# A change to a kernel

A Trainium2 kernel in raw Bass. Each change is traced through the code before it is run; then its result is given, and at the end why.

## The inputs

From the reference program:

~~~python
D_MODEL = 1024
BATCH = 1
SEQ = 256
DEPTH = 2
GRID_W = 64
CTX_LEN = 256
N_MIXERS = 3
MIX_CONV = 0
MIX_ATTN = 1
MIX_MLSTM = 2
NORM_EPS = 1e-6
FFN_HIDDEN = 2816
CONV_WIDTH = 3
ATTN_HEAD_DIM = 128
ATTN_Q_HEADS = D_MODEL // ATTN_HEAD_DIM
ATTN_KV_HEADS = 2
ATTN_GROUP = ATTN_Q_HEADS // ATTN_KV_HEADS
ATTN_Q_DIM = ATTN_Q_HEADS * ATTN_HEAD_DIM
ATTN_KV_DIM = ATTN_KV_HEADS * ATTN_HEAD_DIM
ATTN_QKV_DIM = ATTN_Q_DIM + 2 * ATTN_KV_DIM
Q_BLOCK = 128
ROPE_THETA = 10000.0
MLSTM_HEADS = 4
MLSTM_DV = D_MODEL // MLSTM_HEADS
MLSTM_DK = MLSTM_DV // 2
MLSTM_CHUNK = 64
MLSTM_KD = MLSTM_HEADS * MLSTM_DK
MLSTM_N_GATES = 4 * MLSTM_HEADS
MLSTM_KVG_DIM = MLSTM_KD + D_MODEL + MLSTM_N_GATES
MLSTM_IN_DIM = MLSTM_KVG_DIM + MLSTM_KD + D_MODEL
N_MEM = 256
D_MIX = D_MODEL
SB_HEADS = 8
SB_HEAD_DIM = (D_MIX // 2) // SB_HEADS
SB_WIDTH = SB_HEADS * SB_HEAD_DIM
SB_BLOCK = 128
RET_HEADS = 4
RET_HEAD_DIM = (D_MIX // 2) // RET_HEADS
RET_WIDTH = RET_HEADS * RET_HEAD_DIM
def setup_inputs(seed=0):
    out = dict(first_inputs(seed))
    for name, value in second_inputs(seed + 1).items():
        if name != "x":
            out[name + "_2"] = value
    return out
def setup_inputs(seed=0):
    import zlib
    import numpy as np
    out = dict(_drawn_inputs(seed))
    spreads = {}
    factors = {'attn_q_g': 6.551,
     'attn_k_g': 6.704,
     'mix_norm_2': 3.548,
     'sb_norm_2': 4.801,
     'ret_norm_2': 5.603,
     'xa_norm_2': 8.0,
     'mem_norm_2': 7.642,
     'peer_norm_2': 8.139,
     'final_norm_2': 32.161}
    for name, (base, spread) in spreads.items():
        noise = np.random.default_rng([zlib.crc32(name.encode()), seed]).standard_normal(out[name].shape)
        drawn = base * np.exp(spread * noise) if base else spread * noise
        out[name] = jnp.asarray(drawn.astype(out[name].dtype))
    for name, factor in factors.items():
        out[name] = (out[name] * factor).astype(out[name].dtype)
    return out
~~~

## The kernel

This version passes the check below. Parts that the changes do not touch are left out, as marked.

~~~python
from contextlib import ExitStack, contextmanager
import numpy as np
P = 128
D = 1024
KD = D // P
TOK = 256
F = 2816
KF = F // P
SLOTS = 4
MOD_UNITS = 144
MOD_TILE = [3, 0, 4, 5, 1, 6, 2, 7]
MOD_BY_PE, MOD_BY_DVE = (1, 4, 6), (0, 2, 3, 5, 7)
# ... lines 13 to 15 left out
UNIT = 1024
UNITS_1 = 4 * (2 * KF + 2 * KD * 2) + 24 + 8 + 12 + 8
UNITS_ROUTED = 28 + 8 + 8 + 16 + 8 + 16 + 4
UNITS_2 = UNITS_ROUTED + 2 * 128
# ... lines 20 to 24 left out
SBH, SBD = 8, 64
RH = 4
XH = 4
PH, PK, NK = 8, 16, 128
SPAN = 384
CTX, LAT = slice(0, TOK), slice(TOK, 2 * TOK)
ROUTING, SPREAD, TRIP = NK // 4, 4, 12
GROUPS = TOK // SPREAD
TRIPS, TRIP_GROUPS = (NK - ROUTING) // TRIP, TRIP * 2 // 3
# ... lines 34 to 40 stand in the diff
UNITS_H = 28
CONSTS = ["ident", "ones", "iota", "zeros"]
CONST_COLS = P * len(CONSTS) + 1
MIX_CONSTS = ["ones64", "tri", "causal", "turn_ret"]
MIX_COLS = P * len(MIX_CONSTS) + 2 * TOK + RH * SPAN
# ... lines 46 to 69 stand in the diff
def tile_out(c):
    return c + 1 + 2 * sum(c >= tiles.stop for tiles in QUERY_TILES)
def scores_out(u, s):
    return query_tiles(u).stop + 2 * u + s + 1
# ... lines 74 to 87 left out
def repeat(eng, trips, tallies, per):
    start = {t.name: t.n for t in tallies}
    with eng.Fori(0, trips) as i:
        for t in tallies:
            if per.get(t.name):
                t.loops.append((i, per[t.name]))
        yield i
        went = {t.name: t.n - start[t.name] for t in tallies if t.n != start[t.name]}
        wanted = {name: per.get(name) for name in went}
        assert went == wanted, (went, wanted)
    for t in tallies:
        if per.get(t.name):
            t.loops.pop()
            t.n = start[t.name] + trips * per[t.name]
def two_blocks(nc, io):
# ... lines 103 to 107 left out
    with ctx:
        def sb(name, cols, dt=f32):
# ... lines 110 to 121 left out
        vecs2 = sb("vecs2", VEC2_COLS)
        layer_vecs = sb("layer_vecs", LAYER_VECS)
        stats = sb("stats", 64)
# ... lines 125 to 127 left out
        roots_of, inverse_of, query_scale, key_scale, row_scale = rms[:, 0:4], rms[:, 4:8], rms[:, 8:10], rms[:, 10:12], rms[:, 12:14]
# ... lines 129 to 136 left out
            def take(self, name, cols, dt=f32, **dims):
                start, self.at = self.at, self.at + cols
                assert self.at <= self.end, (name, self.at - self.end)
                tile = nc.alloc_sbuf_tensor_at(name, [P, cols], dt, offset=region + 4 * start)[:, :]
                if dims:
                    (k, n), = dims.items()
                    tile = tile.rearrange(f"p ({k} t) -> p {k} t", **{k: n})
                return tile
# ... lines 145 to 151 left out
        def arena(first=0):
            return Area(arena_at + first, arena_cols - first)
# ... lines 154 to 191 left out
        x2 = area.take("x2", KD * TOK, k=KD)
        h2 = area.take("h2", KD * TOK, k=KD)
# ... lines 194 to 237 left out
        best_p = area.take("best_p", TOK, u32)
        half_u = area.take("half_u", 2 * TOK, u32, a=2)
        area.at += 2 * TOK
# ... lines 241 to 246 stand in the diff
        hot_area_rows = Area(0, HOT)
        hot_rows = hot_area_rows.take("hot_rows", 3 * SPREAD * P, f32r).rearrange("p (c q n) -> p c q n", c=3, q=SPREAD)
        hot_gated = hot_area_rows.take("hot_gated", 4 * SPREAD * P, f32r)\
# ... lines 250 to 271 left out
        after = P * len(MIX_CONSTS)
# ... lines 273 to 275 left out
        ident, ones = const("ident"), const("ones")
        ps_pairs = [ctx.enter_context(nc.psum_tensor(f"bank{n}", [P, 1024], f32)) for n in range(4)]
        ps = [ps_pairs[n // 2][:, n % 2 * 512:(n % 2 + 1) * 512] for n in range(8)]
# ... lines 279 to 291 left out
        def mod_col(layer, sub, kind, tile, stream, n=1):
# ... lines 293 to 301 left out
        raw_full = [sem(f"raw_full{s}") for s in range(SLOTS)]
        unit_used = sem("unit_used")
        for name in [
# ... lines 305 to 317 left out
            "key_scale", "tile_high", "tile_low",
# ... lines 319 to 325 left out
            "score_ready", "max_ready", "exp_ready", "prob_ready", "flipped", "flip_copied", "pv_ready", "o_copied",
            "z_ready", "z_copied", "soft_ready", "stick_in", "stick_summed", "stick_arg", "stick_exp", "broken", "broken_o",
            "ret_scored", "ret_decayed", "ret_o",
            "mixed_ready", "mean_ready", "centred",
            "best_ready", "gate_exp", "choice_ready", "choice_flipped", "picked_ready",
            "rows_ready", "hot_ready", "spread", "spread_kept", "spread_copied",
# ... lines 332 to 338 stand in the diff
        def tallies():
            return {n: Tally(n) for n in S}
        block = ctx.enter_context(nc.Block())
        @block.sync
        def _(sp):
            unit = Tally("unit_used")
            def issue(src, cols=UNIT):
                n = unit.n
                if n >= SLOTS:
                    sp.wait_ge(S["low_ready"], unit.value(1 - SLOTS))
                sp.dma_start(raw[:, n % SLOTS * UNIT:n % SLOTS * UNIT + cols], src).then_inc(raw_full[n % SLOTS], 16)
                unit.next()
            def stream(src, count, first=0):
                start = 0
                while unit.n < SLOTS and start < count:
                    issue(src[first + start])
                    start += 1
                trips = (count - start) // 8
                if trips:
                    with repeat(sp, trips, [unit], {"unit_used": 8}) as i:
                        for s in range(8):
                            issue(src[first + (i * 8 + (start + s))])
                for n in range(start + 8 * trips, count):
                    issue(src[first + n])
# ... lines 363 to 368 left out
            def mod_load(s, unit):
                sp.dma_start(mod_raw[:, s * UNIT:(s + 1) * UNIT], io["mod_w"][unit]).then_inc(mod_full[s], 16)
            sp.dma_start(vecs, io["vecs"]).then_inc(cond_loaded, 16)
            sp.dma_start(cond_row, io["cond_rows"]).then_inc(cond_loaded, 16)
            for s in range(8):
                mod_load(s, s)
            sp.dma_start(consts[:, :], io["consts"]).then_inc(x_loaded, 16)
            sp.dma_start(x1[:, :, CTX], io["ctx"]).then_inc(x_loaded, 16)
            sp.dma_start(x1[:, :, LAT], io["x"]).then_inc(x_loaded, 16)
            by_pe, by_dve = Tally("mod_used_pe"), Tally("mod_used_dve")
            by_dve.n = JUNK + len(MOD_BY_DVE)
            for s in range(8):
                if s in MOD_BY_PE:
                    sp.wait_ge(S["mod_used_pe"], by_pe.next())
                else:
                    sp.wait_ge(S["mod_used_dve"], by_dve.next())
# ... lines 385 to 387 left out
            sp.dma_start(vecs2[:, :], io["vecs2"]).then_inc(loaded, 16)
            sp.dma_start(tables_a, io["tables_a"]).then_inc(loaded, 16)
            for n in range(4):
# ... lines 391 to 393 left out
                if n == 3:
                    stream(io["qkv"], 12)
                    stream(io["attn_o"], 8)
                for half in range(2):
                    begun = SLOTS if n == half == 0 else 0
# ... lines 399 to 405 stand in the diff
                stream(io["xa_q"], 8, layer * 8)
                stream(io["xa_o"], 8, layer * 8)
                for u in range(4):
                    for c in query_tiles(u):
                        issue(io["peer_q"][layer * 16 + c])
                    issue(io["keys"][layer * 4 + u], 512)
                stream(io["experts"], NK, layer * 256)
                def acts_load(pair, slot, stored=1):
                    if stored:
                        sp.wait_ge(S[f"spilled{slot}"], spilled[slot].next(16 * stored))
                    sp.dma_start(acts_in[:, 2 * slot:2 * slot + 2, :], acts_dram[pair]).then_inc(S[f"acts_back{slot}"], 16)
# ... lines 417 to 420 left out
                sp.wait_ge(S["weighted"], weighted.next(2))
                acts_load(2, 0, 0)
                with repeat(sp, NK // 4 - 2, [unit, *spilled], {"unit_used": 4, "spilled0": 16, "spilled1": 16}) as i:
                    for n in range(4):
                        issue(io["experts"][i * 4 + (layer * 256 + (NK + 8 + n))])
                        if n % 2:
                            acts_load(i * 2 + (3 + n // 2), 1 - n // 2)
                sp.wait_ge(S["weighted"], weighted.next(NK - 6))
# ... lines 429 to 438 stand in the diff
            T = tallies()
            all_t = list(T.values())
            def low_part(slot):
                col = slice(slot * UNIT, (slot + 1) * UNIT)
                pool.wait_ge(S["high_ready"], T["high_ready"].next())
                pool.tensor_tensor(low[:, col], raw[:, col], high[:, col].bitcast(f32), ALU.subtract)\
                    .then_inc(S["low_ready"], 1)
            def low_parts(units):
                with repeat(pool, units // SLOTS, all_t, {"high_ready": SLOTS}):
                    for slot in range(SLOTS):
# ... lines 449 to 455 stand in the diff
                low_parts(UNITS_H - SLOTS)
                pool.wait_ge(S["head_ready"], T["head_ready"].next(4))
                for slot in range(SLOTS):
                    low_part(slot)
                low_parts(UNITS_POOL - UNITS_H - SLOTS)
                T["high_ready"].next(UNITS_2 - UNITS_POOL)
        @block.tensor
        def _(pe):
            T = tallies()
            all_t = list(T.values())
            unit = T["unit_used"]
            def take():
                slot = unit.n % SLOTS
                pe.wait_ge(S["low_ready"], unit.next())
                return [part[:, slot * UNIT:(slot + 1) * UNIT] for part in (high, low)]
# ... lines 471 to 500 left out
            def wait(name, k=1):
                pe.wait_ge(S[name], T[name].next(k))
            def stay_busy(n, bank):
                for _ in range(n):
                    pe.matmul(ps[bank][:, P:2 * P], ident, ones, start=True, stop=True)
            def norm_sums(sq, cols, gathered=True, alone=True):
                def add(k):
# ... lines 508 to 521 left out
            def norm_scale(cols, alone=True, late=False):
                if alone and not late:
                    stay_busy(*FILL_INVERSE)
                wait("inverted")
                for c in range((cols.stop - cols.start) // P):
                    mm = pe.matmul(ps[7][:, c * P:(c + 1) * P], inverse_of[:, c:c + 1].to_broadcast([P, P]), ident,
                                   start=True, stop=True)
                mm.then_inc(S["scale_ready"], 1)
                if alone:
                    stay_busy(*((2, 6) if late else FILL_TILE[cols.stop - cols.start]))
            def norm(sq, cols):
                norm_sums(sq, cols)
                norm_scale(cols)
# ... lines 535 to 540 left out
                    wait("normed", per_tile)
# ... lines 542 to 549 left out
                T["normed"].next(per_tile * (KD - KD // 2))
# ... lines 551 to 612 left out
                T["evacuated"].next(token_tiles)
# ... lines 614 to 731 left out
            for c in range(8):
                mm = pe.matmul(ps[4 + c // 4][:, c % 4 * P:(c % 4 + 1) * P], head_inverse[:, c:c + 1].to_broadcast([P, P]),
                               ident, start=True, stop=True)
# ... lines 735 to 741 left out
            wait("head_ready")
            turn_queries(2, 7)
            query(7)
            def last_queries():
# ... lines 746 to 748 left out
                mm.then_inc(S["head_summed"], 1)
            T["evacuated"].next(QH + KVH)
            wait("head_ready", 2)
            project_rows([ps[2 + s][:, 0:KVH * HD] for s in range(4)], pair_rows(h1_hi, h1_lo), KVH * HD, between=last_queries)
            T["evacuated"].next(4)
            wait("head_ready", 2)
# ... lines 755 to 763 left out
            whole = slice(0, TOK)
            T["squared"].next(KD)
            def layer_sums():
                wait("gathered")
                pe.wait_ge(S["squared"], T["squared"].value())
                for k in (0, KD - 1):
                    for c in range(2):
# ... lines 771 to 777 stand in the diff
                def between_first(u, first):
                    if u == 1:
                        layer_sums()
                    if u == 2:
                        norm_scale(whole, alone=False)
# ... lines 783 to 801 left out
                wait("mix_loaded", 16)
                for hd in range(SBH):
                    if hd >= 4:
                        wait("z_copied")
# ... lines 806 to 909 left out
                evacuated, split = T["evacuated"].n, T["split"].n + KD
# ... lines 911 to 913 left out
                            wait("tile_low", KD)
# ... lines 915 to 933 left out
                def hidden(e):
                    wait("gelu_done")
                    project(ps[e % 2][:, 0:TOK], h)
                def spread(g):
                    wait("hot_ready")
                    wait("spread_copied")
# ... lines 940 to 943 left out
                    mm.then_inc(S["spread"], 1)
# ... lines 945 to 947 left out
                wait("choice_ready")
                for a in (2, 0, 1):
                    for s in range(2):
                        mm = pe.transpose(ps[4 + a][:, s * P:(s + 1) * P], choice[:, a, s * P:(s + 1) * P], ident)
                    mm.then_inc(S["choice_flipped"], 1)
# ... lines 953 to 958 left out
                def output(b, first=False, last=False):
                    wait("weighted")
                    w = take()
                    for s in range(2):
                        for half in range(2):
                            mm = paired3(ps[4 + 2 * s + half][:, :],
# ... lines 965 to 973 stand in the diff
                    output(m % 2, first=(m == 0))
# ... lines 975 to 982 stand in the diff
                wait("rows_copied", 2)
                for k in range(KD):
                    flip_rows(0, k)
                wait("rows_copied")
                for k in range(KD):
                    if k == KD // 2:
                        wait("row_copied")
                    mm = flip_rows(1, k)
                    if k % 2:
# ... lines 992 to 1000 stand in the diff
            all_t = list(T.values())
            def wait(name, k=1):
                act.wait_ge(S[name], T[name].next(k))
            def refill():
# ... lines 1005 to 1010 left out
                act.activation(high[:, slot * UNIT:(slot + 1) * UNIT], raw[:, slot * UNIT:(slot + 1) * UNIT], ACT.Copy)\
                    .then_inc(S["high_ready"], 1)
            def used(k=1):
                for n in range(k):
                    wait("unit_used")
                    refill()
            T["gelu_done"].n = 2
            T["spread"].n = 2
            def square(x, sq, k, cols):
                act.activation(sq[:, k, cols], x[:, k, cols], ACT.Square).then_inc(S["squared"], 1)
# ... lines 1021 to 1036 left out
            def roots(cols):
                wait("summed")
                n = (cols.stop - cols.start) // P
                act.activation(roots_of[:, 0:n], ps[6][:, 0:n], ACT.Sqrt, bias=eps, scale=1.0 / D).then_inc(S["rooted"], 1)
            def shift(layer, sub, streams):
                wait("vectors_ready")
                for k in range(KD):
                    for cols, stream in streams:
                        wait("scaled")
                        out = h1_hi[:, k, cols] if len(streams) == 2 else h3_hi[:, k, :]
                        act.activation(out, h1[:, k, cols], ACT.Identity,
                                       bias=mod_col(layer, sub, 0, k, stream)).then_inc(S["normed"], 1)
# ... lines 1049 to 1084 left out
            def softmax_heads(items, scale, keys, out, n_out, ahead=None):
# ... lines 1086 to 1093 left out
                def exponentials(n):
                    wait("max_ready")
                    act.activation(probs[:, n % 2, 0:keys], score_bank(n)[:, 0:keys], ACT.Exp,
                                   bias=stats[:, 2 + n % 2:3 + n % 2], scale=scale(n),
                                   accum_out=stats[:, 4 + n % 2:5 + n % 2]).then_inc(S["exp_ready"], 1)
# ... lines 1099 to 1150 left out
            def heads_to_sbuf(parts, first):
                for u, (out, squared) in enumerate(parts):
# ... lines 1153 to 1155 left out
                    act.activation(by_halves(squared), bank, ACT.Square).then_inc(S["evacuated"], 1)
                    refill()
            def head_root(first, n):
                wait("head_summed")
                act.activation(head_roots[:, first:first + n], ps[6][:, first:first + n], ACT.Sqrt, bias=eps, scale=1.0 / HD)\
                    .then_inc(S["head_rooted"], 1)
# ... lines 1162 to 1169 left out
            for s in range(4):
                act.activation(av[:, s, :], ps[2 + s][:, 0:KVH * HD], ACT.Copy).then_inc(S["evacuated"], 1)
            T["evacuated"].next(14)
            softmax_heads([(h, qt) for h in range(QH) for qt in range(2)], lambda n: head_inverse[:, 8 + n:9 + n], 512,
                          lambda h, qt: ao_hi[:, h:h + 1, qt * P:(qt + 1) * P], 1)
            residual_squares(x1, squares1, LAT, 1)
# ... lines 1176 to 1182 stand in the diff
                act.dma_start(tables_m, io["tables_m"]).then_inc(S["mix_loaded"], 16)
                used(6)
                wait("mem_loaded", 16)
                squares(mem_raw, mem_squares, whole)
                used(4)
# ... lines 1188 to 1192 left out
                for c in range(4):
                    used(1)
                    wait("evacuated")
                    act.activation(r_g[:, c, :], r_g[:, c, :], ACT.Silu).then_inc(S["gate_ready"], 1)
                act.preload_act_table_set("natural_log_exp_and_others")
                for hd in range(SBH):
                    wait("z_ready")
                    act.activation(z[:, hd * SPAN:(hd + 1) * SPAN], ps[hd % 4][:, 0:SPAN], ACT.Copy, scale=SBD ** -0.5)\
                        .then_inc(S["z_copied"], 1)
                for half in range(2):
                    wait("z_copied", 4)
                    part = slice(half * 4 * SPAN, (half + 1) * 4 * SPAN)
                    act.activation(soft[:, part], z[:, part], ACT.Abs).then_inc(S["act_step"], 1)
                    wait("act_step")
                    act.activation(soft[:, part], soft[:, part], ACT.Exp, scale=-1.0).then_inc(S["act_step"], 1)
                    wait("act_step")
                    act.activation(soft[:, part], soft[:, part], ACT.Ln, bias=1.0).then_inc(S["soft_ready"], 1)
                def memory_keys(c, bank):
                    wait("unit_used")
                    act.activation(by_halves(x_k[:, c, :]), unpaired(ps[bank][:, 0:TOK]), ACT.Copy).then_inc(S["evacuated"], 1)
# ... lines 1213 to 1270 left out
                def tile_high(k):
                    wait("scaled")
                    act.activation(h2_hi[:, k, :], h2[:, k, :], ACT.Copy).then_inc(S["tile_high"], 1)
                for u in range(4):
# ... lines 1275 to 1286 left out
                    for s in range(2):
                        act.activation(scores[:, s, 4 * u:4 * u + 4, :],
                                       ps[key_bank(u) + s][:, :].rearrange("p (c k) -> p c k", c=4), ACT.Copy,
                                       scale=key_scale[:, s:s + 1])\
# ... lines 1291 to 1316 left out
                wait("best_ready")
                act.activation(choice[:, 2, :], choice[:, 2, :], ACT.Exp).then_inc(S["gate_exp"], 1)
# ... lines 1319 to 1322 left out
                for a, out in ((2, gates_of), (0, picked[:, 1, :]), (1, picked[:, 0, :])):
                    wait("choice_flipped")
                    act.activation(out, ps[4 + a][:, 0:TOK], ACT.Copy).then_inc(S["picked_ready"], 1)
                def keep_spread(g, first):
                    wait("spread")
                    sums = ps_pairs[1 + g % 2][:, :].rearrange("p (q n a) -> p a n q", q=SPREAD, a=2)
                    act.activation(weight_of[:, :, bass.ds(first, SPREAD)], sums[:, 0], ACT.Copy).then_inc(S["spread_kept"], 1)
# ... lines 1330 to 1339 left out
                with repeat(act, TRIPS - 1, all_t, {"unit_used": TRIP, "gelu_done": TRIP, "spread": TRIP_GROUPS,
                                                    "spilled0": 4 * TRIP, "spilled1": 4 * TRIP}) as i:
                    trip(i)
                trip(TRIPS - 1, last=True)
                for n in range(2):
                    T[f"spilled{n}"].next(16)
# ... lines 1346 to 1352 stand in the diff
                    act.activation(y_rows[:, 0, half * 512:(half + 1) * 512], ps[4 + half][:, :], ACT.Copy)\
                        .then_inc(S["rows_copied"], 1)
                wait("unit_used")
                act.activation(y_rows[:, 1, 0:512], ps[6][:, :], ACT.Copy).then_inc(S["rows_copied"], 1)
                refill()
                for b in range(4):
                    T["residual_added"].next()
# ... lines 1360 to 1370 stand in the diff
            all_t = list(T.values())
            def wait(name, k=1):
                dve.wait_ge(S[name], T[name].next(k))
            def mark(ins):
                ins.then_inc(S["dve_step"], 1)
                T["dve_step"].next()
            def settle():
                dve.wait_ge(S["dve_step"], T["dve_step"].value())
            def hold():
                dve.memset(idle[:, 13:14], 0.0)
            def invert(n):
                wait("rooted")
                dve.reciprocal(inverse_of[:, 0:n], roots_of[:, 0:n]).then_inc(S["inverted"], 1)
            def norm(x, h, cols, gains, done, split=None, inverted=False, last_low=False, kept_low=False):
                if not inverted:
                    invert((cols.stop - cols.start) // P)
                if kept_low:
                    low_parts(1)
                wait("scale_ready")
                for k in range(KD):
                    if last_low and k == 1:
                        low_parts(1)
                    for c, g in gains(k):
                        dve.scalar_tensor_tensor(out=h[:, k, c], in0=x[:, k, c], scalar=g,
                                                 in1=ps[7][:, c.start - cols.start:c.stop - cols.start],
                                                 op0=ALU.mult, op1=ALU.mult).then_inc(S[done], 1)
                    if split and k >= 1:
                        split(k - 1)
                if split:
                    split(KD - 1)
# ... lines 1401 to 1410 left out
            def low_parts(units):
                for _ in range(units):
                    slot = T["high_ready"].n % SLOTS
                    col = slice(slot * UNIT, (slot + 1) * UNIT)
                    wait("high_ready")
                    lower(low[:, col], raw[:, col], high[:, col]).then_inc(S["low_ready"], 1)
# ... lines 1417 to 1489 left out
            def late_sum(slot, u, stream):
                dve.wait_ge(S["late_used"], T["late_used"].next())
                dve.tensor_tensor_reduce(out=late_junk,
                                         in0=late_raw[:, (2 * slot + u) * UNIT:(2 * slot + u + 1) * UNIT], in1=cond_rows[:, stream, :],
                                         scale=1.0, scalar=0.0, op0=ALU.mult, op1=ALU.add,
                                         accum_out=mod_sums[:, 0, 2 * u + stream:2 * u + stream + 1])\
# ... lines 1496 to 1513 left out
                    dve.tensor_copy(by_halves(x2[:, o, :]), total).then_inc(S["residual_added"], 1)
# ... lines 1515 to 1554 left out
            for half in range(2):
                c = 16 * half
                units = list(enumerate(MOD_BY_DVE))
                for turn in ([[(u, s, stream) for u, s in units] for stream in range(2)] if half == 0 else
# ... lines 1559 to 1561 left out
                    for u, s, stream in turn:
# ... lines 1563 to 1565 left out
                        dve.tensor_tensor_reduce(out=mod_junk[:, n * UNIT:(n + 1) * UNIT],
                                                 in0=mod_raw[:, s * UNIT:(s + 1) * UNIT], in1=cond_rows[:, stream, :],
                                                 scale=1.0, scalar=0.0, op0=ALU.mult, op1=ALU.add,
                                                 accum_out=mod_sums[:, half, 2 * u + stream:2 * u + stream + 1])\
# ... lines 1570 to 1596 left out
            def modulated(layer, sub, cols, streams, **first):
                def split(k):
# ... lines 1599 to 1673 left out
                dve.tensor_tensor(part, part, tmp, ALU.add).then_inc(S["head_ready"], 1)
# ... lines 1675 to 1680 left out
                dve.tensor_tensor(part, part, tmp, ALU.add).then_inc(S["head_ready"], 1)
# ... lines 1682 to 1699 left out
            wait("head_rooted")
# ... lines 1701 to 1713 left out
            assert T["high_ready"].n == UNITS_1 + SLOTS
            whole = slice(0, TOK)
            def plain(x, parts, first, h=h2):
                def split(k):
                    wait("normed")
# ... lines 1719 to 1726 stand in the diff
                mark(dve.reciprocal(row_scale, roots_of[:, 0:2]))
                wait("scale_ready")
                mark(dve.tensor_copy(inverse_tile, ps[7][:, 0:TOK]))
# ... lines 1730 to 1748 left out
                wait("rooted")
                dve.reciprocal(inverse_of[:, 0:2], roots_of[:, 0:2]).then_inc(S["inverted"], 1)
                for c in range(4):
                    scaled_tile(r_qk[:, 4 + c, :], c)
                wait("scale_ready")
# ... lines 1754 to 1788 left out
                        dve.tensor_tensor(diag(soft, hd), diag(soft, hd), mask, ALU.mult).then_inc(S["stick_in"], 1)
# ... lines 1790 to 1796 left out
                    dve.tensor_tensor(stick[:, col], ps[hd % 4][:, 0:SPAN], z[:, col], ALU.add).then_inc(S["stick_arg"], 1)
# ... lines 1798 to 1862 left out
                    dve.wait_ge(S["evacuated"], T["evacuated"].at(evacuated + tile_out(c)))
                    lower(by_halves(p_q_lo[:, c, :]), unpaired(ps[c % 4][:, 0:TOK]), by_halves(p_q_hi[:, c, :]))\
                        .then_inc(S["split"], 1)
                def tile_low(k):
                    wait("tile_high")
                    lower(h2_lo[:, k, :], h2[:, k, :], h2_hi[:, k, :]).then_inc(S["tile_low"], 1)
                def best_16(values, src, where, groups, between=None):
                    step = iter(range(5))
                    def end():
# ... lines 1872 to 1982 left out
                    dve.tensor_tensor(out, sums[:, 1], out, ALU.add).then_inc(S["spread_copied"], 1)
                    T["spread_copied"].next()
                hold()
                with repeat(dve, TRIPS, all_t, {"spread": TRIP_GROUPS, "hot_ready": TRIP_GROUPS, "rows_ready": TRIP_GROUPS,
                                                "spread_kept": TRIP_GROUPS, "spread_copied": TRIP_GROUPS}) as i:
                    for e in range(TRIP):
# ... lines 1989 to 1994 left out
                        if e % 3 < 2:
                            wait("hot_ready")
                def weigh(m, j):
                    if m % 2 == 0:
                        wait(f"acts_back{m // 2 % 2}", 16)
                    b = m % 2
                    for out in (weighed_hi[:, b, :], weighed[:, b, :]):
                        mark(dve.tensor_tensor(out, acts_in[:, m % 4, :], weight_of[:, j, :], ALU.mult))
                    settle()
                    lower(weighed_lo[:, b, :], weighed[:, b, :], weighed_hi[:, b, :]).then_inc(S["weighted"], 1)
                dve.wait_ge(S["spread_copied"], T["spread_copied"].value(2))
# ... lines 2006 to 2008 left out
                dve.wait_ge(S["low_ready"], T["high_ready"].value())
                hold()
                with repeat(dve, NK // 4 - 1, all_t, {"unit_used": 4, "dve_step": 8, "high_ready": 4,
                                                      "acts_back0": 16, "acts_back1": 16}) as i:
                    for m in range(4):
# ... lines 2014 to 2031 stand in the diff
                                      x2[:, 2 * b:2 * b + 2, :], ALU.add).then_inc(S["residual_added"], 1)
                    own_residual(1)
                    if b:
                        next_tiles(b - 1)
                next_tiles(3)
                wait("squared", 3)
# ... lines 2038 to 2041 left out
                mark(dve.tensor_tensor(squares0[:, 0, :], squares0[:, 0, :], squares0[:, 1, :], ALU.add))
                wait("squared")
                settle()
                mark(dve.tensor_tensor(squares0[:, 0, :], squares0[:, 0, :], squares0[:, 6, :], ALU.add))
# ... lines 2046 to 2052 stand in the diff
        "ident": np.eye(P),
        "ones": np.ones((P, P)),
        "ones64": (i[:, None] // SBD == i[None, :] // SBD),
        "tri": i[:, None] >= i[None, :],
# ... lines 2057 to 2060 left out
    for name, half in (("turn_axial", 32), ("turn_ret", 64)):
# ... lines 2062 to 2100 left out
def columns(v):
    return v.reshape(-1, P).T
def features(x):
    return np.ascontiguousarray(x.T.reshape(KD, P, -1).transpose(1, 0, 2))
def kernel(**inputs):
# ... lines 2106 to 2114 left out
    experts = np.empty((2, NK, 2, P, UNIT), np.float32)
# ... lines 2116 to 2121 left out
    per_layer = [columns(np.concatenate([a[n][l] for n in
                 ("mix_norm_2", "sb_norm_2", "ret_norm_2", "xa_norm_2", "mem_norm_2", "peer_norm_2")])) for l in range(2)]
    vecs = np.concatenate([
        twice(columns(a["mod_b"])), twice(columns(a["norm_g"])), columns(a["conv_k"]), columns(a["attn_q_g"]),
        columns(a["attn_k_g"]),
        np.stack([columns(a["c"]), columns(a["c_ctx"])], axis=2).reshape(P, 16)], axis=1)
    consts, tables_a, tables_m = constant_columns()
    early, late = mod_units(a["mod_w"])
    arrays = {
# ... lines 2131 to 2137 stand in the diff
        "mem": features(a["mem_2"][0]),
        "cond_rows": np.concatenate([a["c"].reshape(1, D), a["c_ctx"].reshape(1, D)], axis=1),
        "mod_w": early,
        "mod_late": late,
# ... lines 2142 to 2159 left out
        "experts": ordered.reshape(512, P, UNIT),
    }
    nc = bacc.Bacc("TRN2", target_bir_lowering=False, num_devices=1, dynamic_dma_scratch_size=1024)
    feeds, io = {}, {}
    for name, array in arrays.items():
# ... lines 2165 to 2171 stand in the diff
~~~

## The check

Each version is built for the chip and then run in the instruction-level simulator with its race detector on. The run must end, and the outputs must be finite and agree with the reference within bounds. A version can fail by a data race, a semaphore race, a deadlock, NaN or inf, wrong values, a read of memory that it has not written, or a refusal by the build. The simulator fills memory that was never written with NaN and refuses most reads of bytes that still belong to an earlier tile.

## Change 1, to the kernel above

~~~diff
--- before.py
+++ after.py
@@ -34,7 +34,6 @@
 PAIRS = NK // 2
 UNITS_POOL = UNITS_ROUTED + NK
 FILL_SQUARES, FILL_INVERSE = {512: (5, 7), 256: (2, 7)}, (3, 7)
-FILL_END = 32
 FILL_TILE = {512: (8, 6), 256: (4, 6)}
 FILL_WEIGHED = 11
 FILL_FIRST = 5
@@ -46,24 +45,8 @@
 V_MODB, V_NORMG, V_CONVK, V_QG, V_KG, V_C = 0, 288, 384, 408, 409, 410
 VEC_COLS = 426
 LAYER_VECS = 40
-V_FINAL = 2 * LAYER_VECS
-VEC2_COLS = V_FINAL + 8
-PER_LAYER = {
-    "unit_used": UNITS_2, "mem_loaded": 16, "mix_loaded": 16, "x2_stored": 16, "x2_back": 16, "residual_added": 2 * KD + 4, "evacuated": 68,
-    "squared": 3 * KD + 2 + 4, "gathered": 4, "summed": 4, "rooted": 4, "inverted": 3, "scale_ready": 3, "normed": 4 * KD,
-    "z_ready": SBH, "z_copied": SBH, "soft_ready": 2, "stick_in": SBH, "stick_summed": SBH, "stick_arg": SBH,
-    "stick_exp": SBH, "broken": 1, "broken_o": 1,
-    "head_turned": 4, "head_ready": 4, "ret_scored": RH, "ret_decayed": RH, "ret_o": 1,
-    "head_summed": 3, "head_rooted": 2, "head_inverted": 2, "head_scaled": 2, "mean_ready": 1, "centred": 1, "mixed_ready": 1,
-    "score_ready": 2 * XH, "max_ready": 2 * XH, "exp_ready": 2 * XH, "prob_ready": 2 * XH, "flipped": 2 * XH,
-    "flip_copied": 2 * XH, "pv_ready": 2 * XH, "o_copied": 2 * XH,
-    "best_ready": 1, "gate_exp": 1, "choice_ready": 1, "choice_flipped": 3, "picked_ready": 3,
-    "rows_ready": GROUPS, "hot_ready": GROUPS, "spread": GROUPS, "spread_kept": GROUPS, "spread_copied": GROUPS,
-    "spilled0": 8 * PAIRS, "spilled1": 8 * PAIRS, "acts_back0": 8 * PAIRS, "acts_back1": 8 * PAIRS,
-    "gelu_done": NK, "weighted": NK,
-    "rows_done": 1, "rows_copied": 3, "row_copied": 1, "rows_flipped": 4, "act_step": 4 + SBH, "dve_step": 607, "high_ready": UNITS_2, "low_ready": UNITS_2,
-    "key_scale": 1, "tile_high": KD, "tile_low": KD, "split": 4 * KD + 2 * XH + 16, "gate_ready": 4, "scaled": 2 * KD,
-}
+LAYERS = 2
+VEC2_COLS = LAYERS * LAYER_VECS
 QUERY_TILES = (range(0, 5), range(5, 9), range(9, 16), range(16, 16))
 def query_tiles(u):
     return QUERY_TILES[u]
@@ -241,6 +224,10 @@
         choice = area.take("choice", 3 * TOK, a=3)
         weight_of = arena().take("weight_of", NK * TOK, j=NK)
         y_rows = arena(4096).take("y_rows", 2 * D, s=2)
+        rows_out = arena(2048).take("rows_out", 2 * D, s=2)
+        gain_rows = arena(6144).take("gain_rows", D)
+        square_rows = arena(7168).take("square_rows", 4 * 512, n=4)
+        row_parts, row_bias, row_roots, row_inverse = [stats[:, 52 + c:52 + c + n] for c, n in ((0, 4), (4, 2), (6, 2), (8, 2))]
         h2_hi = h2_area.take("h2_hi", KD * TOK, f32r, k=KD)
         h2_lo = h2_area.take("h2_lo", KD * TOK, f32r, k=KD)
         hot = Area(0, HOT).take("hot", HOT)
@@ -332,7 +319,7 @@
             "spilled0", "spilled1", "acts_back0", "acts_back1",
             "gelu_done", "weighted", "rows_done", "rows_copied", "row_copied", "rows_flipped",
             "act_step", "dve_step",
-            "out_ready", "out_stored",
+            "gain_loaded", "row_squared", "row_biased", "row_rooted", "row_inverted", "row_gained", "left_ready", "right_ready", "out_stored",
         ]:
             sem(name)
         S = sems
@@ -399,7 +386,7 @@
                     stream(io["w13"], 2 * HALF - begun, n * 2 * KF + half * 2 * HALF + begun)
                     stream_down(io["w2"][n], half)
             spilled, weighted = [Tally("spilled0"), Tally("spilled1")], Tally("weighted")
-            with repeat(sp, 2, [unit, *spilled, weighted], PER_LAYER) as layer:
+            for layer in range(LAYERS):
                 stream(io["w_in"], 28, layer * 28)
                 stream(io["xa_kv"], 16, layer * 16)
                 stream(io["w_out"], 8, layer * 8)
@@ -429,10 +416,13 @@
                 weighted.next(4)
                 acts_load(PAIRS - 1, 1, 0)
             assert unit.n == UNITS
-            stream(io["experts"], SLOTS)
-            for first, end in ((0, 4), (4, 7), (7, KD)):
-                sp.wait_ge(S["out_ready"], end)
-                sp.dma_start(io["out"][:, first:end, :], h2[:, first:end, :]).then_inc(S["out_stored"], 16)
+            sp.wait_ge(S["left_ready"], 1)
+            sp.wait_ge(S["right_ready"], 1)
+            sp.dma_start(io["out"][0], rows_out[:, 0, :]).then_inc(S["out_stored"], 16)
+            for half, ready in enumerate(("left_ready", "right_ready")):
+                sp.wait_ge(S[ready], 2)
+                sp.dma_start(io["out"][1][:, half * 512:(half + 1) * 512], rows_out[:, 1, half * 512:(half + 1) * 512])\
+                    .then_inc(S["out_stored"], 16)
             sp.wait_ge(S["out_stored"], 48)
         @block.gpsimd
         def _(pool):
@@ -449,7 +439,7 @@
                         low_part(slot)
             T["high_ready"].n = UNITS_1 + SLOTS
             T["head_ready"].n = 5
-            with repeat(pool, 2, all_t, PER_LAYER):
+            for layer in range(LAYERS):
                 pool.wait_ge(S["low_ready"], T["high_ready"].value())
                 for slot in range(SLOTS):
                     low_part(slot)
@@ -771,7 +761,7 @@
                         mm = pe.matmul(ps[6][:, c:c + 1], squares0[:, k, c * P:(c + 1) * P], ones[:, 0:1],
                                        start=(k == c == 0), stop=(k == KD - 1), skip_group_check=True)
                 mm.then_inc(S["summed"], 1)
-            with repeat(pe, 2, all_t, PER_LAYER):
+            for layer in range(LAYERS):
                 def tile_scaled(k):
                     wait("normed")
                     wait("split")
@@ -965,9 +955,10 @@
                                          [part[:, b, s * P:(s + 1) * P] for part in (weighed_hi, weighed_lo)],
                                          [part[:, half * 512:(half + 1) * 512] for part in w], first, last,
                                          skip_group_check=True)
-                        if last and s == 0:
-                            mm.then_inc(S["rows_done"], 1)
-                    mm.then_inc(unit_used, 1)
+                            if last and (layer == LAYERS - 1 or (s, half) == (0, 1)):
+                                mm.then_inc(S["rows_done"], 1)
+                    if not (last and layer == LAYERS - 1):
+                        mm.then_inc(unit_used, 1)
                 pe.wait_ge(S["gelu_done"], T["gelu_done"].value(1))
                 stay_busy(FILL_WEIGHED, 0)
                 for m in range(4):
@@ -975,8 +966,16 @@
                 with repeat(pe, NK // 4 - 2, all_t, {"unit_used": 4, "weighted": 4}):
                     for m in range(4):
                         output(m % 2)
+                wait("x2_back", 16)
+                if layer == LAYERS - 1:
+                    for s in range(2):
+                        for k in range(KD):
+                            pe.matmul(ps[4 + 2 * s + k // 4][:, k % 4 * P:(k % 4 + 1) * P], x2[:, k, s * P:(s + 1) * P], ident,
+                                      start=False, stop=False, skip_group_check=True)
                 for m in range(4):
                     output(m % 2, last=(m == 3))
+                if layer == LAYERS - 1:
+                    break
                 def flip_rows(s, k):
                     return pe.transpose(ps[k // 2][:, k % 2 * TOK + s * P:k % 2 * TOK + (s + 1) * P],
                                         y_rows[:, s, k * P:(k + 1) * P], ident)
@@ -992,9 +991,6 @@
                         mm.then_inc(S["rows_flipped"], 1)
                 T["residual_added"].next(KD // 2)
                 T["squared"].next(4)
-            stay_busy(FILL_END, 6)
-            layer_sums()
-            norm_scale(whole, alone=False)
         @block.scalar
         def _(act):
             T = tallies()
@@ -1176,7 +1172,7 @@
             act.wait_ge(loaded, 32)
             ffn(1, 2, LAT, one, (None, None), x2, squares0, (h2_hi, lambda k: vecs2[:, k:k + 1]))
             whole = slice(0, TOK)
-            with repeat(act, 2, all_t, PER_LAYER) as layer:
+            for layer in range(LAYERS):
                 used(2)
                 roots(whole)
                 act.dma_start(mem_raw, io["mem"]).then_inc(S["mem_loaded"], 16)
@@ -1346,7 +1342,12 @@
                 with repeat(act, NK // 4 - 4, all_t, {"unit_used": 4}):
                     used(4)
                 act.dma_start(x2, x2_dram).then_inc(S["x2_back"], 16)
+                if layer == LAYERS - 1:
+                    act.dma_start(gain_rows, io["final_rows"]).then_inc(S["gain_loaded"], 16)
                 act.preload_act_table_set("sqrt_and_others")
+                if layer == LAYERS - 1:
+                    used(12)
+                    break
                 used(15)
                 wait("rows_done")
                 for half in range(2):
@@ -1360,11 +1361,27 @@
                     act.wait_ge(S["residual_added"], T["residual_added"].value(2))
                     for k in (2 * b, 2 * b + 1):
                         act.activation(h2_hi[:, k, :], x2[:, k, :], ACT.Copy,
-                                       scale=vecs2[:, bass.ds(layer * LAYER_VECS + (LAYER_VECS + k), 1)])\
+                                       scale=vecs2[:, LAYER_VECS + k:LAYER_VECS + k + 1])\
                             .then_inc(S["normed"], 1)
                     act.activation(squares0[:, 2 * b:2 * b + 2, :], x2[:, 2 * b:2 * b + 2, :], ACT.Square)\
                         .then_inc(S["squared"], 1)
-            roots(whole)
+            def row_root(s):
+                wait("row_biased")
+                act.wait_ge(S["row_squared"], 2 * s + 2)
+                act.activation(row_roots[:, s:s + 1], row_parts[:, 2 * s + 1:2 * s + 2], ACT.Sqrt, bias=row_bias[:, s:s + 1],
+                               scale=1.0 / D).then_inc(S["row_rooted"], 1)
+            for s in range(2):
+                for half in range(2):
+                    wait("rows_done")
+                    n = 2 * s + half
+                    act.activation(square_rows[:, n, :], ps[4 + n][:, :], ACT.Square, accum_out=row_parts[:, n:n + 1])\
+                        .then_inc(S["row_squared"], 1)
+                row_root(s)
+            for s in range(2):
+                act.wait_ge(S["row_gained"], 2 * s + 1)
+                wait("row_inverted")
+                act.activation(rows_out[:, s, 0:512], y_rows[:, s, 0:512], ACT.Copy, scale=row_inverse[:, s:s + 1])\
+                    .then_inc(S["left_ready"], 1)
         @block.vector
         def _(dve):
             T = tallies()
@@ -1719,8 +1736,8 @@
                     lower(parts[1][:, k, :], h[:, k, :], parts[0][:, k, :]).then_inc(S["split"], 1)
                 T["scaled"].next(KD)
                 norm(x, h, whole, lambda k: [(whole, layer_vecs[:, first + k:first + k + 1])], "scaled", split)
-            with repeat(dve, 2, all_t, PER_LAYER) as layer:
-                mark(dve.tensor_copy(layer_vecs[:, :], vecs2[:, bass.ds(layer * LAYER_VECS, LAYER_VECS)]))
+            for layer in range(LAYERS):
+                mark(dve.tensor_copy(layer_vecs[:, :], vecs2[:, layer * LAYER_VECS:(layer + 1) * LAYER_VECS]))
                 settle()
                 wait("rooted")
                 dve.reciprocal(inverse_of[:, 0:2], roots_of[:, 0:2]).then_inc(S["inverted"], 1)
@@ -2014,18 +2031,22 @@
                         wait("unit_used")
                         weigh(m + 2, i * 4 + (m + 2))
                         low_parts(1)
-                for m in range(3):
+                for m in range(2):
                     wait("unit_used")
-                    if m < 2:
-                        weigh(m + 2, NK - 2 + m)
-                    low_parts(1)
+                    weigh(m + 2, NK - 2 + m)
+                    if layer < LAYERS - 1:
+                        low_parts(1)
+                if layer == LAYERS - 1:
+                    break
+                wait("unit_used")
+                low_parts(1)
                 wait("unit_used")
                 dve.tensor_copy(y_rows[:, 1, 512:D], ps[7][:, :]).then_inc(S["row_copied"], 1)
                 wait("x2_back", 16)
                 def next_tiles(b):
                     for k in (2 * b, 2 * b + 1):
                         lower_gained(k, x2[:, k, :], (h2_hi, h2_lo),
-                                     vecs2[:, bass.ds(layer * LAYER_VECS + (LAYER_VECS + k), 1)])
+                                     vecs2[:, LAYER_VECS + k:LAYER_VECS + k + 1])
                 for b in range(4):
                     wait("rows_flipped")
                     dve.tensor_tensor(x2[:, 2 * b:2 * b + 2, :], ps[b][:, :].rearrange("p (k t) -> p k t", k=2),
@@ -2046,7 +2067,30 @@
                 settle()
                 dve.memset(idle[:, 11:12], 0.0).then_inc(S["gathered"], 1)
                 low_parts(1)
-            norm(x2, h2, whole, lambda k: [(whole, vecs2[:, V_FINAL + k:V_FINAL + k + 1])], "out_ready")
+            def gained_rows(s, half):
+                n, cols = 2 * s + half, slice(half * 512, (half + 1) * 512)
+                wait("rows_done")
+                dve.tensor_tensor(y_rows[:, s, cols], ps[4 + n][:, :], gain_rows[:, cols], ALU.mult).then_inc(S["row_gained"], 1)
+            def row_bias_of(s):
+                dve.wait_ge(S["row_squared"], 2 * s + 1)
+                dve.tensor_scalar(row_bias[:, s:s + 1], row_parts[:, 2 * s:2 * s + 1], 1.0 / D, 1e-6, ALU.mult, ALU.add)\
+                    .then_inc(S["row_biased"], 1)
+            def scaled_rows_out(s):
+                wait("row_rooted")
+                dve.reciprocal(row_inverse[:, s:s + 1], row_roots[:, s:s + 1]).then_inc(S["row_inverted"], 1)
+                dve.wait_ge(S["row_gained"], 2 * s + 2)
+                dve.wait_ge(S["row_inverted"], s + 1)
+                dve.tensor_scalar(rows_out[:, s, 512:D], y_rows[:, s, 512:D], row_inverse[:, s:s + 1], None, ALU.mult)\
+                    .then_inc(S["right_ready"], 1)
+            dve.wait_ge(S["gain_loaded"], 16)
+            gained_rows(0, 0)
+            row_bias_of(0)
+            gained_rows(0, 1)
+            gained_rows(1, 0)
+            row_bias_of(1)
+            gained_rows(1, 1)
+            scaled_rows_out(0)
+            scaled_rows_out(1)
 def constant_columns():
     i = np.arange(P)
     one = {
@@ -2131,7 +2175,8 @@
         "consts": consts,
         "tables_a": tables_a,
         "tables_m": tables_m,
-        "vecs2": np.concatenate(per_layer + [columns(a["final_norm_2"])], axis=1),
+        "vecs2": np.concatenate(per_layer, axis=1),
+        "final_rows": np.broadcast_to(a["final_norm_2"].reshape(1, D), (P, D)),
         "vecs": vecs,
         "x": features(a["x"][0]),
         "ctx": features(a["ctx"][0]),
@@ -2165,7 +2210,7 @@
         array = np.ascontiguousarray(array)
         feeds[f"in_{name}"] = array
         io[name] = nc.dram_tensor(f"in_{name}", array.shape, mybir.dt.from_np(array.dtype), kind="ExternalInput").ap()
-    io["out"] = nc.dram_tensor("out", (P, KD, TOK), mybir.dt.float32, kind="ExternalOutput").ap()
+    io["out"] = nc.dram_tensor("out", (2, P, D), mybir.dt.float32, kind="ExternalOutput").ap()
     two_blocks(nc, io)
     got = run_bass_kernel_spmd(nc, [feeds], core_ids=[0]).results[0]["out"]
-    return np.ascontiguousarray(np.asarray(got).transpose(2, 1, 0).reshape(1, TOK, D))
+    return np.ascontiguousarray(np.asarray(got).reshape(1, TOK, D))
~~~

### Trace

1. The hunks, in order.
 - Constants: `FILL_END`, `V_FINAL` and `PER_LAYER` go. `LAYERS = 2` arrives and `vecs2` shrinks to 80 columns.
 - Arena: new views `rows_out` (2048..4095), `gain_rows` (6144..7167) and `square_rows` (7168..9215). Four small slices of `stats` use columns 52 to 61.
 - Semaphores: `out_ready` is replaced by nine names, among them `row_squared`, `row_gained` and `gain_loaded`.
 - SP: the layer loop becomes Python, the four extra expert units go, and output leaves in three DMAs from `rows_out`.
 - Pool: the layer loop becomes Python.
 - PE: the same, plus a wait on `x2_back`, identity matmuls of `x2` into banks 4 to 7, four `rows_done` increments in the last layer, and a `break`.
 - ACT: the same loop, the `gain_rows` DMA, `used(12)`, and a tail of squares, roots and left halves.
 - DVE: the same loop, fewer `low_parts`, and a tail of gains, biases, reciprocals and right halves.
 - Host: `final_rows`, and `out` shaped `(2, P, D)`.

2. Does unrolling leave every tally where `repeat` left it? `repeat` asserts that each tally that moved moved by its `per` amount, so a moved tally advances the same way in a Python loop. `repeat` also ended with `t.n = start[t.name] + trips * per[t.name]` for every tally with an entry, including those the engine never touched. A Python loop does not advance untouched tallies. Any tail `wait(name)` on a name that engine did not count in layer 0 therefore needs a check.

3. Streaming counts. The old SP issued four units past the end; those are gone. ACT's last layer formerly did `used(15)` and one more `refill()`, 16 refills, and now does `used(12)`, four fewer. DVE's last layer drops `low_parts(1)` for two values of m, for the third unit, and the final one, also four. Refills, subtractions and issues fall by the same four. The final PE output drops its `unit_used` increment, and the printed DVE and ACT tails do not wait for it. The counts agree.

4. New matmuls. `pe.matmul(ps[4 + 2 * s + k // 4][:, k % 4 * P:...], x2[:, k, s * P:(s + 1) * P], ident, start=False...)` gives x2's block transposed: 128 tokens by 128 features. For s=1, k=7 the target is bank 7, columns 384..511, inside the bank. Every column was written by the earlier outputs of the group, so the has_written bits are set and `start=False` adds, as the Trainium skill's PSUM page states. PE waits for `x2_back`, 16 then 32, and it counts in both layers because the wait stands before the `if`. The reload of `x2` is therefore ordered before the read.

5. New SBUF views. `gain_rows` lies over `weight_of` j=24..27 and `square_rows` over j=28..35. The DMA is issued on ACT after `with repeat(act, NK // 4 - 4, all_t, {"unit_used": 4})`, when PE has consumed products weighted from far later j. The DVE reads of j=24..35 feed those outputs, so the overwrite comes after them. `rows_out` covers j=8..15 and `y_rows` j=16..23, and both are written later still. These places close.

6. Who increments `rows_done`? `if last and (layer == LAYERS - 1 or (s, half) == (0, 1))`. Layer 0 gives one increment, at (0,1), so the semaphore stands at 1. The last layer gives four: 2 after bank 4, 3 after bank 5, 4 after bank 6, 5 after bank 7.

7. ACT on `rows_done`. In layer 0 it runs `wait("rows_done")`, so its tally is 1. The last layer breaks before that line. The tail's four waits ask for 2, 3, 4 and 5, matching banks 4, 5, 6 and 7. This side is right.

8. DVE on `rows_done`. The tail has `wait("rows_done")` in `gained_rows`. In layer 0 the DVE reaches bank 7 by `wait("unit_used")` and then `dve.tensor_copy(y_rows[:, 1, 512:D], ps[7][:, :])`, with no `rows_done` count in the printed lines around it. The old `PER_LAYER` entry `"rows_done": 1` would have advanced the tally silently; the Python loop does not. The tally is 0 on entry to the tail, and the four waits ask for 1, 2, 3 and 4. A count in a left-out DVE line would change this, but none of the printed lines has one.

9. Is the read ordered some other way? `gained_rows(0, 0)` asks for `rows_done >= 1`, true since layer 0, and reads `ps[4]`. The wait before it is `gain_loaded` 16, set by a DMA that ACT issues before `used(12)`, so it says nothing about PE's last units. The last DVE `unit_used` waits stand in `for m in range(2)` before `weigh(m + 2, ...)`, which prepares the final two products. PE cannot have consumed those two when the DVE moves on, and both write bank 4 with `output(m % 2, last=(m == 3))`. No semaphore lies between those matmuls and the DVE's read of bank 4.

10. The next calls. `gained_rows(0, 1)` asks for 2, which means bank 4 finished, and reads bank 5 while PE may still be writing it. `gained_rows(1, 0)` asks for 3 and reads bank 6 one increment early; `gained_rows(1, 1)` asks for 4 and reads bank 7 one early. `row_bias_of(0)` waits for ACT's square of bank 4 at `row_squared` 1, which needs `rows_done` 2, so it does not cover bank 5. All four reads lack the needed edge.

11. The rest of the tail. ACT's root for s waits `row_biased` and `row_squared >= 2s + 2`. DVE waits `row_rooted`, `row_gained >= 2s + 2` and `row_inverted >= s + 1` before scaling. ACT waits `row_gained >= 2s + 1` and `row_inverted` before the left half. SP waits both first halves, then each second half. These have matching counts and no cycle. ACT's Square and DVE's multiply may also read one bank together; the Trainium skill's PSUM page says reads of a bank by two engines collide too, and only `rows_done` precedes each.

12. Weighing. No build refusal or deadlock shows in the printed lines. The early DVE read of bank 4 against PE's last accumulating matmuls is unordered on every schedule and precedes any comparison of values. Wrong numbers would follow, but the race detector should report first. The forecast is a data race on PSUM banks 4 to 7, with left-out DVE bookkeeping the only doubt.

Verdict before the run: it fails with a data race (chance of passing: 8 in 100).

### Result

The version failed with a data race.

~~~text
PsumBankConflict: PSUM bank conflict (core 0): DVE READ(bank2) and the earlier PE WRITE(bank2) both use PSUM bank 4, partitions 0-31, and nothing orders them: the earlier instruction is PE instruction #22034 and engine DVE is only synchronized with PE instructions through #22031.
Prior Instruction I-17452 :  PE Matmult out=[dt.float32@bank2_set:[[1024, 128], [1, 512]]] in=[dt.float32r@high_set+2048:[[4096, 128], [1, 256], [256, 2]], dt.float32r@weighed_lo_126_set:[[512, 128], [1, 128]]] start_tensor_calc=False stop_tensor_calc=False tile_size=(128, 128) tile_position=(0, 0) 
Current Instruction I-28172 : DVE TensorTensor wait:S[rows_done]>=1 out=[dt.float32@y_rows_115_set:[[2048, 128], [1, 512]]] in=[dt.float32@bank2_set:[[1024, 128], [1, 512]], dt.float32@gain_rows_117_set:[[1024, 128], [1, 512]]] op=AluOpType.mult  update:S[row_gained]++1
~~~

## Trying a fix

Steps 8 and 9 found it: the DVE line waits for rows_done at 1, yet PE #22034 still writes bank 4. The DVE must count layer 0's increment. Step 11's unordered ACT and DVE bank reads are mended too, by waiting for row_squared.

~~~diff
--- before.py
+++ after.py
@@ -2042,4 +2042,5 @@
                 low_parts(1)
                 wait("unit_used")
+                T["rows_done"].next()
                 dve.tensor_copy(y_rows[:, 1, 512:D], ps[7][:, :]).then_inc(S["row_copied"], 1)
                 wait("x2_back", 16)
@@ -2070,4 +2071,5 @@
             def gained_rows(s, half):
                 n, cols = 2 * s + half, slice(half * 512, (half + 1) * 512)
+                dve.wait_ge(S["row_squared"], n + 1)
                 wait("rows_done")
                 dve.tensor_tensor(y_rows[:, s, cols], ps[4 + n][:, :], gain_rows[:, cols], ALU.mult).then_inc(S["row_gained"], 1)
~~~

The DVE now asks for rows_done 2, 3, 4 and 5, one finished bank each, and reads each bank after ACT has squared it. No cycle arises: ACT's first root needs row_biased 1, which needs only row_squared 1, and the second needs row_biased 2, which needs row_squared 3. The remaining risk is a hidden fault in the new tail, such as the reuse of the arena or the identity matmuls. Chance of passing: 84 in 100.

The patched version passed the check.

The run confirms a simulator pass for both hunks together, though the patched version was not run on a chip. The patch cures the race. `row_squared` n + 1 already implies `rows_done` n + 2, so that wait alone in `gained_rows` would do. ACT and DVE lose their simultaneous read of one bank. The forecast's "needs only row_squared 1" is false: `gained_rows(0, 0)` comes first on the DVE and also needs `gain_loaded` 16.

## Why change 1 failed

Before the change, the `PER_LAYER` entry `"rows_done": 1` advanced the DVE's tally inside `repeat`, and that version's tail read no output sum from banks 4 to 7. The Trainium skill's PSUM page gives the rule: two engines may not use one bank and quadrant at once, reads included. It says a chip raises `PSUM_COLLISION` and returns wrong data; the sums could be unfinished too.

The trace in hindsight. The forecast of a data race was right. Step 8 decided it, with step 9, and the message settles the doubt about left-out DVE lines.

Step 1 is false in "`out_ready` is replaced by nine names": eight are new, since `out_stored` stood already. Step 9 overstates "PE cannot have consumed those two": the DVE still waits for `gain_loaded` before the read, so PE may have consumed them by then; the fault is that nothing orders it.

Step 5 rested partly on left-out ACT lines.

Step 11 named a second hazard, ACT and DVE reading one bank together. No run reported it.

To carry over. When a counted loop helper that advances every listed tally is replaced by a plain loop, check each engine that later waits on a semaphore it did not count in the earlier trips, and compare its threshold with the increments already made.
